# A change to a kernel

A Trainium2 kernel in Tile for eight cores. Each change is traced through the code before it is run; then its result is given, and at the end why.

## The reference

~~~python
import jax, jax.numpy as jnp
from jax import lax
import numpy as np
D_MODEL = 1024
BATCH = 1
SEQ = 1024
DEPTH = 1
CONV_WIDTH = D_MODEL // 2
RWKV_WIDTH = D_MODEL - CONV_WIDTH
RWKV_HEAD = 64
RWKV_HEADS = RWKV_WIDTH // RWKV_HEAD
CONV_K = 31
DECAY_LORA = 64
A_LORA = 64
GATE_LORA = 160
D_FF = 2816
FFN_CONV_K = 3
N_RWKV_IN = 3 * RWKV_WIDTH + DECAY_LORA + A_LORA + GATE_LORA
N_IN = 2 * CONV_WIDTH + N_RWKV_IN
RWKV_SPLITS = (RWKV_WIDTH, 2 * RWKV_WIDTH, 3 * RWKV_WIDTH,
               3 * RWKV_WIDTH + DECAY_LORA, 3 * RWKV_WIDTH + DECAY_LORA + A_LORA)
RMS_EPS = 1e-6
LN_EPS = 1e-5
LNX_EPS = 64e-5
kernel_name = 'hymba_conformer_rwkv7_convffn_adaln'
def rms_norm(x, g):
    xf = x.astype(jnp.float32)
    y = xf * lax.rsqrt(jnp.mean(xf * xf, axis=-1, keepdims=True) + RMS_EPS)
    return (y * g.astype(jnp.float32)).astype(x.dtype)
def layer_norm(x, eps):
    xf = x.astype(jnp.float32)
    mu = jnp.mean(xf, axis=-1, keepdims=True)
    d = xf - mu
    return d * lax.rsqrt(jnp.mean(d * d, axis=-1, keepdims=True) + eps)
def causal_dwconv(x, w, b):
    K, C = w.shape
    y = lax.conv_general_dilated(x, w[:, None, :].astype(x.dtype), window_strides=(1,),
                                 padding=[(K - 1, 0)],
                                 dimension_numbers=('NWC', 'WIO', 'NWC'),
                                 feature_group_count=C)
    return y + b
def wkv7_scan(r, decay, k, v, kk, a):
    B, T, H, N = r.shape
    def step(S, inp):
        r_t, w_t, k_t, v_t, kk_t, a_t = inp
        s_kk = jnp.einsum('bhij,bhj->bhi', S, kk_t)
        S = (S * w_t[:, :, None, :] - s_kk[..., None] * (a_t * kk_t)[:, :, None, :]
             + v_t[..., None] * k_t[:, :, None, :])
        return S, jnp.einsum('bhij,bhj->bhi', S, r_t)
    xs = tuple(jnp.moveaxis(z.astype(jnp.float32), 1, 0) for z in (r, decay, k, v, kk, a))
    S0 = jnp.zeros((B, H, N, N), jnp.float32)
    _, ys = lax.scan(step, S0, xs)
    return jnp.moveaxis(ys, 0, 1)
def token_mix(h, w_in, conv_dw_w, conv_dw_b, conv_ln_g, conv_ln_b, rwkv_mu, w0, w2,
              a0, a2, g2, k_k, k_a, r_k, lnx_g, lnx_b, w_out):
    B, T, _ = h.shape
    f32 = jnp.float32
    p = h @ w_in
    p_conv, p_rw = p[..., :2 * CONV_WIDTH], p[..., 2 * CONV_WIDTH:]
    u, u_gate = jnp.split(p_conv, 2, axis=-1)
    u = u * jax.nn.sigmoid(u_gate)
    u = causal_dwconv(u, conv_dw_w, conv_dw_b)
    u = jax.nn.silu((layer_norm(u, LN_EPS) * conv_ln_g + conv_ln_b).astype(h.dtype))
    prev = jnp.pad(p_rw, ((0, 0), (1, 0), (0, 0)))[:, :-1]
    p_rw = p_rw + (prev - p_rw) * rwkv_mu
    r, k, v, wd, ad, gd = jnp.split(p_rw, RWKV_SPLITS, axis=-1)
    w_log = -jax.nn.softplus(-(w0 + jnp.tanh(wd) @ w2).astype(f32)) - 0.5
    decay = jnp.exp(-jnp.exp(w_log))
    a = jax.nn.sigmoid(a0 + ad @ a2)
    g = jax.nn.sigmoid(gd) @ g2
    heads = lambda z: z.reshape(B, T, RWKV_HEADS, RWKV_HEAD)
    kk = heads(k * k_k).astype(f32)
    kk = kk / jnp.maximum(jnp.sqrt(jnp.sum(kk * kk, axis=-1, keepdims=True)), 1e-12)
    k = k * (1.0 + (a - 1.0) * k_a)
    rh, kh, vh = heads(r), heads(k), heads(v)
    y = wkv7_scan(rh, heads(decay), kh, vh, kk, heads(a))
    y = layer_norm(y, LNX_EPS).reshape(B, T, RWKV_WIDTH) * lnx_g + lnx_b
    bonus = jnp.sum((rh * kh * r_k).astype(f32), axis=-1, keepdims=True) * vh.astype(f32)
    y = ((y + bonus.reshape(B, T, RWKV_WIDTH)) * g).astype(h.dtype)
    return jnp.concatenate([u, y], axis=-1) @ w_out
def channel_mix(h, w_up, ffn_dw_w, ffn_dw_b, w_down):
    z = causal_dwconv(h @ w_up, ffn_dw_w, ffn_dw_b)
    z_gate, z_val = jnp.split(z, 2, axis=-1)
    return (jax.nn.silu(z_gate) * z_val) @ w_down
def setup_float32(seed: int = 0) -> dict:
    key = jax.random.key(0)
    ks = jax.random.split(key, 32)
    L = DEPTH
    nrm = lambda k, shape, s: jax.random.normal(k, shape, jnp.float32) * s
    return {
        'x': nrm(ks[0], (BATCH, SEQ, D_MODEL), 1.0),
        'c': nrm(ks[1], (BATCH, D_MODEL), 1.0),
        'ada_w': nrm(ks[2], (L, D_MODEL, 6 * D_MODEL), 0.5 * D_MODEL ** -0.5),
        'ada_b': nrm(ks[3], (L, 6 * D_MODEL), 0.02),
        'mix_pre_g': 1.0 + nrm(ks[4], (L, D_MODEL), 0.05),
        'mix_post_g': 1.0 + nrm(ks[5], (L, D_MODEL), 0.05),
        'w_in': nrm(ks[6], (L, D_MODEL, N_IN), D_MODEL ** -0.5),
        'conv_dw_w': nrm(ks[7], (L, CONV_K, CONV_WIDTH), CONV_K ** -0.5),
        'conv_dw_b': nrm(ks[8], (L, CONV_WIDTH), 0.02),
        'conv_ln_g': 1.0 + nrm(ks[9], (L, CONV_WIDTH), 0.05),
        'conv_ln_b': nrm(ks[10], (L, CONV_WIDTH), 0.02),
        'rwkv_mu': jax.random.uniform(ks[11], (L, N_RWKV_IN), jnp.float32),
        'w0': jax.random.uniform(ks[12], (L, RWKV_WIDTH), jnp.float32, minval=-5.0, maxval=1.0),
        'w2': nrm(ks[13], (L, DECAY_LORA, RWKV_WIDTH), 0.5 * DECAY_LORA ** -0.5),
        'a0': nrm(ks[14], (L, RWKV_WIDTH), 0.5),
        'a2': nrm(ks[15], (L, A_LORA, RWKV_WIDTH), 0.5 * A_LORA ** -0.5),
        'g2': nrm(ks[16], (L, GATE_LORA, RWKV_WIDTH), GATE_LORA ** -0.5),
        'k_k': 0.85 + nrm(ks[17], (L, RWKV_WIDTH), 0.05),
        'k_a': 1.0 + nrm(ks[18], (L, RWKV_WIDTH), 0.05),
        'r_k': nrm(ks[19], (L, RWKV_HEADS, RWKV_HEAD), 0.1),
        'lnx_g': 1.0 + nrm(ks[20], (L, RWKV_WIDTH), 0.05),
        'lnx_b': nrm(ks[21], (L, RWKV_WIDTH), 0.02),
        'w_out': nrm(ks[22], (L, D_MODEL, D_MODEL), D_MODEL ** -0.5),
        'ffn_pre_g': 1.0 + nrm(ks[23], (L, D_MODEL), 0.05),
        'ffn_post_g': 1.0 + nrm(ks[24], (L, D_MODEL), 0.05),
        'w_up': nrm(ks[25], (L, D_MODEL, 2 * D_FF), D_MODEL ** -0.5),
        'ffn_dw_w': nrm(ks[26], (L, FFN_CONV_K, 2 * D_FF), FFN_CONV_K ** -0.5),
        'ffn_dw_b': nrm(ks[27], (L, 2 * D_FF), 0.02),
        'w_down': nrm(ks[28], (L, D_FF, D_MODEL), D_FF ** -0.5),
    }
def reference_float32(x, c, ada_w, ada_b, mix_pre_g, mix_post_g, w_in, conv_dw_w, conv_dw_b,
              conv_ln_g, conv_ln_b, rwkv_mu, w0, w2, a0, a2, g2, k_k, k_a, r_k,
              lnx_g, lnx_b, w_out, ffn_pre_g, ffn_post_g, w_up, ffn_dw_w, ffn_dw_b,
              w_down):
    for l in range(DEPTH):
        mod = jax.nn.silu(c) @ ada_w[l] + ada_b[l]
        sh_m, sc_m, gt_m, sh_f, sc_f, gt_f = jnp.split(mod[:, None, :], 6, axis=-1)
        h = rms_norm(x, mix_pre_g[l]) * (1.0 + sc_m) + sh_m
        m = token_mix(h, w_in[l], conv_dw_w[l], conv_dw_b[l], conv_ln_g[l], conv_ln_b[l],
                      rwkv_mu[l], w0[l], w2[l], a0[l], a2[l], g2[l], k_k[l], k_a[l],
                      r_k[l], lnx_g[l], lnx_b[l], w_out[l])
        x = x + gt_m * rms_norm(m, mix_post_g[l])
        h = rms_norm(x, ffn_pre_g[l]) * (1.0 + sc_f) + sh_f
        f = channel_mix(h, w_up[l], ffn_dw_w[l], ffn_dw_b[l], w_down[l])
        x = x + gt_f * rms_norm(f, ffn_post_g[l])
    return x
_drawn_inputs = setup_float32
def setup_float32(seed=0):
    import zlib
    import numpy as np
    out = dict(_drawn_inputs(seed))
    spreads = {}
    factors = {'mix_pre_g': 2.736,
     'mix_post_g': 3.394,
     'conv_dw_b': 7.297,
     'conv_ln_g': 15.844,
     'conv_ln_b': 38.348,
     'w2': 4.748,
     'k_k': 34.796,
     'k_a': 4.057,
     'lnx_g': 19.837,
     'lnx_b': 52.64,
     'ffn_pre_g': 2.963,
     'ffn_post_g': 4.189,
     'ffn_dw_b': 7.504}
    for name, (base, spread) in spreads.items():
        noise = np.random.default_rng([zlib.crc32(name.encode()), seed]).standard_normal(out[name].shape)
        drawn = base * np.exp(spread * noise) if base else spread * noise
        out[name] = __import__('jax').numpy.asarray(drawn.astype(out[name].dtype))
    for name, factor in factors.items():
        out[name] = (out[name] * factor).astype(out[name].dtype)
    return out
def setup_inputs():
    return {k: jnp.asarray(v).astype(jnp.bfloat16) for k, v in setup_float32(0).items()}
def reference(**inputs):
    out = reference_float32(**{k: v.astype(jnp.float32) for k, v in inputs.items()})
    return jax.tree.map(lambda v: v.astype(jnp.bfloat16), out)
~~~

## The kernel

This version passes the check below. Parts that the changes do not touch are left out, as marked.

~~~python
import numpy as np
import ml_dtypes
import concourse.tile as tile
import concourse.bass as bass
from concourse import mybir
from concourse.libnrt import PhysicalAddress
from concourse.replica_groups import get_dma_mask_from_physical, logical_to_physical_core_id
BF = mybir.dt.bfloat16
F32 = mybir.dt.float32
AF = mybir.ActivationFunctionType
OP = mybir.AluOpType
A8 = ("core_a", "core_b", "hbm")
GROUP = [list(range(8))]
NT = 22
HALF = 11
LOG2 = 0.6931471805599453
def input_shard_spec():
    return {"ada_w": (None, A8, None), "c": (None, A8)}
def _consts():
    p = np.arange(128)
    s = p % 64
    t = np.arange(64)
# ... lines 23 to 35 left out
def kernel(tc, ins, outs):
    nc = tc.nc
    out = outs[0]
    V, S, G, T = nc.vector, nc.scalar, nc.gpsimd, nc.tensor
    NOSYNC = mybir.DependencyInfo(mybir.DependencyClass.NoSync, mybir.DependencyReason.DATA)
    after = {}
    class Ordered:
        def __init__(self, eng, key):
            self.eng, self.key = eng, key
        def __getattr__(self, name):
            f = getattr(self.eng, name)
            def call(*a, **kw):
                r = f(*a, **kw)
                if self.key in after:
                    tc.add_manual_dep(r.ins, after[self.key].ins.name, NOSYNC, reason="order")
                return r
            return call
    V, T, S = Ordered(V, "V"), Ordered(T, "T"), Ordered(S, "S")
    SYNC = mybir.DependencyInfo(mybir.DependencyClass.Sync, mybir.DependencyReason.DATA)
    const_np = _consts()
    const_d = nc.inline_tensor(const_np, name="kconst")
    flag_d = nc.inline_tensor(np.tile(np.array([[0, 1, 1, 1, 1, 1, 1, 1]], np.float32), (128, 1)), name="kflag")
# ... lines 58 to 62 left out
    PSB = {"A": 2, "Y": 2, "U": 1, "B": 3}
    def PS(shape=(128, 512), dt=F32, tag="A"):
        return ps_p.tile(list(shape), dt, tag=tag, bufs=PSB[tag], name="ps_" + tag)
    def mm(o, l, r, start=True, stop=True, **kw):
        return T.matmul(o, lhsT=l, rhs=r, start=start, stop=stop, **kw)
    def bc(ap, n):
        return ap.unsqueeze(2).broadcast_to([ap.shape[0], ap.shape[1], n])
    cst = big_p.tile([128, const_np.shape[1]], BF, name="cst")
# ... lines 71 to 78 left out
    colA = big_p.tile([128, 128], F32, name="colA")
    colE = big_p.tile([128, 64], F32, name="colE")
    colC = big_p.tile([128, 136], F32, name="colC")
    colD = big_p.tile([128, 64], F32, name="colD")
    xT = big_p.tile([128, 8, 128], BF, name="xT")
    modR = big_p.tile([128, 32], F32, name="modR")
    wout = big_p.tile([128, 8, 1024], BF, tag="wout", name="wout")
    uyT = big_p.tile([128, 8, 128], BF, name="uyT")
    win = big_p.tile([128, 8, 2848], BF, tag="regA", name="win")
    ada_r = big_p.tile([128, 8, 2, 512], BF, tag="regB", name="ada_r")
    diag = big_p.tile([128, 4, 31, 128], BF, tag="regC", name="diag")
# ... lines 90 to 93 left out
    def t1k(shape=(128, 512), dt=BF):
        cnt[0] += 1
        return w.tile(list(shape), dt, tag="t1k", bufs=7, name=f"t1k_{cnt[0]}")
    def t2k(shape=(128, 512), dt=F32):
        cnt[0] += 1
        return w.tile(list(shape), dt, tag="t2k", bufs=6, name=f"t2k_{cnt[0]}")
# ... lines 100 to 102 left out
    ccol = w.tile([128, 1], BF, name="ccol")
# ... lines 104 to 110 left out
    flagt = w.tile([128, 8], F32, name="flagt")
    nc.scalar.dma_start(out=flagt[:], in_=flag_d[:, :])
    rA = w.tile([128, 128], BF, name="rA")
    rE = w.tile([64, 128], BF, name="rE")
    rB = w.tile([128, 128], BF, name="rB")
    rC = w.tile([128, 128], BF, name="rC")
    rD = w.tile([64, 128], BF, name="rD")
# ... lines 118 to 120 left out
    def rows(ap):
        return ap.rearrange("(r c) -> r c", c=128)
    small = []
    rowpos = {}
    def load_rows(t, tl, pos, name, n, src):
        rowpos[name] = (t, pos)
        small.append((tl[pos:pos + n, :], src))
        return pos + n
# ... lines 129 to 133 left out
    w2a2 = w.tile([128, 512], BF, name="w2a2")
    w0a0 = w.tile([1, 2, 512], BF, name="w0a0")
# ... lines 136 to 147 left out
    g2a = w.tile([128, 512], BF, name="g2a")
    g2b = w.tile([32, 512], BF, name="g2b")
    small.append((g2a[:], ins["g2"][0, 0:128, :]))
    small.append((g2b[:], ins["g2"][0, 128:160, :]))
    fw = ins["ffn_dw_w"][0].rearrange("k (j c) -> (k j) c", c=128)
    small.append((rC[:], fw[0:128, :]))
# ... lines 154 to 156 left out
    def cA(name, i=0):
        return cAr(name, 1, i)
    def cAr(name, n, i=0):
        t, q = rowpos[name]
        return (colA if t == "A" else colE)[:, q + i:q + i + n]
    def do_small(n):
        for _ in range(n):
            if small:
                o, i = small.pop(0)
                nc.sync.dma_start(out=o, in_=i)
    wv = ins["w_in"][0].rearrange("(k p) n -> p k n", p=128)
    bulk = []
    def crit():
        return tc.high_priority(offset=4000)
    def bulk_dma(o, i, depth=3):
        d = nc.sync.dma_start(out=o, in_=i)
        if len(bulk) >= depth:
            tc.add_manual_dep(d.ins, bulk[-depth].ins.name, SYNC, reason="pace")
        if bulk:
            tc.add_manual_dep(d.ins, bulk[-1].ins.name, NOSYNC, reason="order")
        bulk.append(d)
        return d
    RW = 1024
# ... lines 180 to 195 left out
    def load_up(t0, n, tag, hold=None, a0=0, a1=99, tl=None):
        if tl is None:
            tl = big_p.tile([128, 8, 2, n * 128], BF, tag=tag, name=f"wup{t0}")
        for a in range(a0, min(a1, n), 2):
            b = min(a + 2, n)
            for gv in range(2):
                base = gv * 2816 + t0 * 128
                d = bulk_dma(tl[:, :, gv, a * 128:b * 128], wuv[:, :, base + a * 128:base + b * 128])
                if hold is not None and a == a0:
                    tc.add_manual_dep(d.ins, hold.ins.name, SYNC, reason="hold")
# ... lines 206 to 208 left out
    ev1 = w.tile([128, 8, 16], F32, name="ev1")
    ev2 = w.tile([128, 8, 32], F32, name="ev2")
    mnR = w.tile([128, 8, 128], BF, name="mnR")
    stR = w.tile([128, 8, 64], BF, name="stR")
    cctx = tc.collective(replica_groups=GROUP, shared_outs=[ev1[:], ev2[:], mnR[:], stR[:]], sems=4)
    cc = cctx.__enter__()
    epsc = w.tile([128, 4], F32, name="epsc")
# ... lines 216 to 219 left out
    mhalf = w.tile([128, 1], F32, name="mhalf")
    V.memset(mhalf[:], -0.5)
    eps6 = big_p.tile([128, 1], F32, name="eps6")
    V.memset(eps6[:], 1e-6)
    def sigmoid_steps(dst, src, tmp, post_bias=None):
        S.activation(tmp, src, AF.Exp, scale=-1.0)
        S.activation(tmp, tmp, AF.Ln, bias=1.0)
        if post_bias is None:
            return S.activation(dst, tmp, AF.Exp, scale=-1.0)
        return S.activation(dst, tmp, AF.Exp, scale=-1.0, bias=post_bias)
    cf = w.tile([128, 4], F32, name="cf")
    V.tensor_scalar(cf[:, 0:1], ccol[:], -40.0, None, OP.max)
    sigmoid_steps(cf[:, 1:2], cf[:, 0:1], cf[:, 2:3])
    csb = w.tile([128, 1], BF, name="csb")
# ... lines 234 to 237 left out
    mine1 = w.tile([128, 16], F32, name="mine1")
    V.tensor_copy(mine1[:], pm[:])
    cc.remote_dma_broadcast_einops(ev1[:], mine1[:], remote_sem=cc.sems[0], repeat="R p f -> S p R f")
    cc.wait_inc(cc.sems[0], 16, acquire=[ev1[:]])
    def cols(dst, src, n, on_act=False):
        pt = PS((128, 128), BF)
        T.transpose(pt[:, 0:n], src[0:n, :], ident[0:n, 0:n])
        if on_act:
            S.activation(dst[:, 0:n], pt[:, 0:n], AF.Copy)
        else:
            V.tensor_copy(dst[:, 0:n], pt[:, 0:n])
    def keep_warm(src, n):
        pw_ = PS()
        for _ in range(n):
            mm(pw_[:], ones, src)
# ... lines 253 to 255 left out
    ss = w.tile([128, 4], F32, name="ss")
    rst = w.tile([128, 4], F32, name="rst")
    flag = w.tile([128, 1], F32, name="flag")
# ... lines 259 to 277 left out
    colB = w.tile([128, 128], BF, name="colB")
    cols(colB, rB, 124, True)
    keep_warm(xn[:, 0:512], 3)
    modM = w.tile([128, 16], F32, name="modM")
    s1 = w.tile([128, 8], F32, name="s1")
    shf = w.tile([128, 8], F32, name="shf")
    hT = w.tile([128, 8, 160], BF, name="hT")
# ... lines 285 to 297 left out
    omu = w.tile([128, 15], F32, name="omu")
    V.tensor_scalar(omu[:], cAr("mu", 15), -1.0, 1.0, OP.mult, OP.add)
    def mkdiag(j):
        for a, b in ((0, 16), (16, 31)):
            G.tensor_tensor(diag[:, j, a:b, :], ident.unsqueeze(1).broadcast_to([128, b - a, 128]),
                            bc(colB[:, 0:124].rearrange("p (k j) -> p k j", j=4)[:, a:b, j], 128), OP.mult)
    for j in range(3):
        mkdiag(j)
    def proj(po, c0, m):
        for k in range(8):
            mm(po, win[:, k, c0:c0 + m], hT[:, k, :], start=(k == 0), stop=(k == 7))
    def shift(dst, po, mi, m=128):
        tmp = w.tile([128, 128], F32, tag="sht", bufs=3, name="sht")
        S.activation(tmp[0:m, :], po[0:m, 32:160], AF.Identity, scale=omu[0:m, mi:mi + 1])
        V.scalar_tensor_tensor(dst, po[0:m, 31:159], cA("mu", mi)[0:m, :], tmp[0:m, :], OP.mult, OP.add)
    rs = w.tile([128, 4, 128], BF, name="rs")
    ks = w.tile([128, 4, 128], BF, name="ks")
    vs = w.tile([128, 4, 128], BF, name="vs")
    def rkv_p(c0, h2, tag="A"):
        pp = PS((128, 2, 160), tag=tag)
        for i in range(2):
            proj(pp[:, i, :], c0 + (h2 * 2 + i) * 128, 128)
        return pp
    def rkv_s(pp, dst, m0, h2):
        for i in range(2):
            j = h2 * 2 + i
            shift(dst[:, j, :], pp[:, i, :], m0 + j)
    def rkv(dst, c0, m0, h2, tag="A"):
        rkv_s(rkv_p(c0, h2, tag), dst, m0, h2)
    uT = w.tile([128, 4, 160], BF, name="uT")
    pconv = PS((128, 4, 128), tag="Y")
    def u_proj_p(j, tag="A"):
        pu = PS((128, 2, 160), tag=tag)
        proj(pu[:, 0, :], j * 128, 128)
        proj(pu[:, 1, :], 512 + j * 128, 128)
        return pu
    def u_proj_s(j, pu):
        ug = w.tile([128, 160], F32, tag="ugt", bufs=3, name="ug")
        V.tensor_scalar(ug[:], pu[:, 1, :], -40.0, None, OP.max)
        us = w.tile([128, 160], F32, tag="ugt", bufs=3, name="us")
        sigmoid_steps(us[:], ug[:], ug[:])
        V.tensor_tensor(uT[:, j, :], pu[:, 0, :], us[:], OP.mult)
    uc = w.tile([128, 4, 128], BF, name="uc")
    def conv(j, q):
        for kk in range(8 * q, min(8 * q + 8, 31)):
            mm(pconv[:, j, :], diag[:, j, kk, :], uT[:, j, 2 + kk:2 + kk + 128], start=(kk == 0), stop=(kk == 30))
        if q == 3:
            S.activation(uc[:, j, :], pconv[:, j, :], AF.Identity, bias=cA("conv_dw_b", j))
# ... lines 346 to 354 left out
    scm = w.tile([128, 512], BF, name="scm")
    V.memset(scm[:], 1.0)
    V.memset(scm[:].rearrange("p (a b) -> p a b", b=64)[:, :, 0:1], 0.0)
    Eex = w.tile([128, 8, 65], BF, name="Eex")
    V.memset(Eex[:, :, 0:1], 1.0)
    Einv = w.tile([128, 4, 128], BF, name="Einv")
    Pend = w.tile([128, 8], F32, name="Pend")
# ... lines 362 to 365 left out
    at = w.tile([128, 4, 128], BF, tag="at", bufs=1, name="at")
    kkn = t1k((128, 4, 128))
    bb = t1k((128, 4, 128))
    gd0 = w.tile([128, 128], F32, name="gd0")
    gd1 = w.tile([128, 128], F32, name="gd1")
    QR = [w.tile([128, 8, 64], BF, name=f"QR{q}") for q in range(2)]
    Bc = w.tile([128, 8, 64], BF, name="Bc")
    km = w.tile([128, 4, 128], BF, tag="km", bufs=1, name="km")
    k2 = w.tile([128, 4, 128], BF, name="k2")
    Kc = w.tile([128, 8, 64], BF, name="Kc")
    Bh = w.tile([128, 8, 64], BF, name="Bh")
    Kh = w.tile([128, 8, 64], BF, name="Kh")
    vc = w.tile([128, 4, 128], BF, tag="vc", bufs=1, name="vc")
    DiagP = w.tile([128, 8, 64], BF, name="DiagP")
    def v8(t):
        return t[:].rearrange("p a (c i) -> p (a c) i", c=2)
    with crit():
# ... lines 383 to 396 left out
        for j in range(4):
            mm(pw[:, j, :], w0a0[0:1, 0, j * 128:(j + 1) * 128], ones[0:1, :], start=True, stop=False)
            mm(pw[:, j, :], w2a2[0:64, j * 128:(j + 1) * 128], lorb[0:64, :], start=False, stop=True)
        V.tensor_scalar(zw[:], pw[:], -40.0, None, OP.max)
        sigmoid_steps(zw[:], zw[:], zw[:], post_bias=mhalf[:])
        pa = PS((128, 4, 128))
        for j in range(4):
            mm(pa[:, j, :], w0a0[0:1, 1, j * 128:(j + 1) * 128], ones[0:1, :], start=True, stop=False)
            mm(pa[:, j, :], w2a2[64:128, j * 128:(j + 1) * 128], lorb[64:128, :], start=False, stop=True)
        V.tensor_scalar(za[:], pa[:], -40.0, None, OP.max)
        V.tensor_tensor_scan(cum[:], scm[:], zw[:].rearrange("p a b -> p (a b)"), 0.0, OP.mult, OP.add)
# ... lines 408 to 429 left out
    oka = w.tile([128, 4], F32, name="oka")
# ... lines 431 to 436 left out
    HC = [(h, c) for h in range(8) for c in range(2)]
    def ro(h):
        return slice(64 * (h % 2), 64 * (h % 2) + 64)
    def co(c):
        return slice(64 * c, 64 * c + 64)
    def mb(m, n=4):
        return m.unsqueeze(1).broadcast_to([128, n, m.shape[1]])
    def tile2(name, shape=(128, 4, 64), tag=None):
        return [w.tile(list(shape), BF, tag=f"{tag or name}_{e}", bufs=1, name=f"{name}_{e}") for e in range(2)]
    def half(tag="A", dt=F32):
        return PS((128, 4, 64), dt, tag=tag)
    Dm, Om, DT = tile2("Dm"), tile2("Om"), tile2("DT")
    RB, KQ, RK = tile2("RB"), tile2("KQ"), tile2("RK")
# ... lines 450 to 466 left out
    def f_m0():
        pm2 = PS((128, 32), tag="U")
        for j in range(32):
            mm(pm2[:, j:j + 1], ada[:, 2048 + j * 128:2048 + (j + 1) * 128], csb[:])
        mine2 = w.tile([128, 32], F32, name="mine2")
        V.tensor_copy(mine2[:], pm2[:])
        cc.remote_dma_broadcast_einops(ev2[:], mine2[:], remote_sem=cc.sems[3], repeat="R p f -> S p R f")
        cc.wait_inc(cc.sems[3], 16, acquire=[ev2[:]])
    after["T"] = pA_mm
    f_m0()
    load_up(0, 4, "regB")
    for j in range(2):
        u_proj_s(j, pus[j])
    for j in range(2, 4):
        u_proj_s(j, u_proj_p(j))
    mkdiag(3)
    rkv(rs, RW, 0, 0)
    rkv(rs, RW, 0, 1)
    after.clear()
    regA = load_up(4, 11, "regA", a1=4)
    RHS = w.tile([128, 8, 128], BF, tag="m2k", bufs=3, name="RHS")
    Vt = w.tile([128, 8, 64], BF, name="Vt")
    Bn = w.tile([128, 8, 64], BF, name="Bn")
    Kn = w.tile([128, 8, 64], BF, name="Kn")
    def tok_major(dst, src_of, scale=None, eng="s"):
        pt = PS((128, 4, 128), BF, tag="U")
        for j in range(4):
            T.transpose(pt[:, j, :], src_of(j), ident)
        i = pt[:].rearrange("p j (e k) -> p (j e) k", e=2)
        if scale is not None:
            S.activation(dst, i, AF.Copy, scale=scale)
        elif eng == "s":
            S.activation(dst, i, AF.Copy)
        else:
            V.tensor_copy(dst, i)
    def masked(dst, src, q, mk):
        for e in range(2):
            pg = half()
            for j in range(4):
                for c in range(2):
                    mm(pg[co(c), j, :], src[ro(e), 2 * j + c, :], QR[q][ro(e), 2 * j + c, :])
            S.activation(dst[e][:], pg[:], AF.Copy)
            G.tensor_tensor(dst[e][:], dst[e][:], mb(mk), OP.mult)
    def f_k2():
        for j in range(4):
            S.activation(km[:, j, :], at[:, j, :], AF.Identity, scale=cA("k_a", j), bias=oka[:, j:j + 1])
    def f_k3():
        V.tensor_tensor(k2[:], km[:], ks[:], OP.mult)
        V.tensor_tensor(Kc[:], v8(k2), v8(Einv), OP.mult)
        G.tensor_tensor(Kh[:], Kc[:], bc(Pend[:], 64), OP.mult)
    def f_v():
        pvm = PS(tag="U")
        mm(pvm[:], bones, vs[:].rearrange("p a b -> p (a b)"))
        V.scalar_tensor_tensor(vc[:].rearrange("p a b -> p (a b)"), pvm[:], -1.0 / 64,
                               vs[:].rearrange("p a b -> p (a b)"), OP.mult, OP.add)
        tok_major(Vt[:], lambda j: vc[:, j, :])
    def f_kq():
        for e in range(2):
            pg = half("U")
            for j in range(4):
                for c in range(2):
                    mm(pg[co(c), j, :], Kc[ro(e), 2 * j + c, :], QR[0][ro(e), 2 * j + c, :])
            V.tensor_tensor(KQ[e][:], pg[:], mb(mG2[:, 0:64]), OP.mult)
    def f_q():
        tok_major(RHS[:, :, 0:64], lambda j: QR[0][:, 2 * j:2 * j + 2, :].rearrange("p a b -> p (a b)"))
    def f_r():
        V.tensor_tensor(QR[1][:], v8(rs), Eex[:, :, 1:65], OP.mult)
        masked(RB, Bc, 1, mG1[:, 64:128])
    def f_rk():
        masked(RK, Kc, 1, mG2[:, 64:128])
    def f_bn():
        tok_major(Bn[:], lambda j: Bh[:, 2 * j:2 * j + 2, :].rearrange("p a b -> p (a b)"), scale=-1.0)
        tok_major(Kn[:], lambda j: Kh[:, 2 * j:2 * j + 2, :].rearrange("p a b -> p (a b)"))
    def f_kv():
        pkv = PS((128, 8, 64), tag="U")
        for h, c in HC:
            mm(pkv[co(c), h, :], KQ[h % 2][co(c), h // 2, :], Vt[co(c), h, :])
        S.activation(RHS[:, :, 64:128], pkv[:], AF.Copy)
    gs0 = t1k((128, 128))
    gs1 = t1k((128, 128))
    gg = w.tile([128, 4, 128], BF, name="gg")
    rk = w.tile([128, 4, 128], BF, tag="km", bufs=1, name="rk")
    brk = w.tile([128, 4, 128], BF, name="brk")
    A1 = w.tile([128, 4, 128], BF, tag="at", bufs=1, name="A1")
    A2 = w.tile([128, 4, 128], BF, tag="vc", bufs=1, name="A2")
    def f_g1():
        V.tensor_scalar(gd0[:], gd0[:], -40.0, None, OP.max)
        sigmoid_steps(gs0[:], gd0[:], gd0[:])
        V.tensor_scalar(gd1[0:32, :], gd1[0:32, :], -40.0, None, OP.max)
        sigmoid_steps(gs1[0:32, :], gd1[0:32, :], gd1[0:32, :])
    def f_g2():
        pgt = PS((128, 4, 128))
        for j in range(4):
            mm(pgt[:, j, :], g2a[:, j * 128:(j + 1) * 128], gs0[:], start=True, stop=False)
            mm(pgt[:, j, :], g2b[:, j * 128:(j + 1) * 128], gs1[0:32, :], start=False, stop=True)
        S.activation(gg[:], pgt[:], AF.Copy)
    def f_b1():
        V.tensor_tensor(rk[:], rs[:], k2[:], OP.mult)
        for j in range(4):
            V.tensor_scalar(brk[:, j, :], bones, cA("r_k", j), None, OP.mult)
    def f_b2():
        pb = PS((128, 4, 128))
        for j in range(4):
            mm(pb[:, j, :], brk[:, j, :], rk[:, j, :])
        V.tensor_tensor(A2[:], pb[:], vs[:], OP.mult)
    def f_b3():
        G.tensor_tensor(A2[:], A2[:], bc(cAr("lnx_b", 4), 128), OP.add)
        G.tensor_tensor(A2[:], A2[:], gg[:], OP.mult)
    def f_b4():
        for j in range(4):
            S.activation(A1[:, j, :], gg[:, j, :], AF.Copy, scale=cA("lnx_g", j))
    mub = t1k((128, 128), F32)
    ud = w.tile([128, 4, 128], BF, name="ud")
    usq = t1k((128, 4, 128))
    ur = t1k((128, 128), F32)
    ul = t2k((128, 4, 128))
    ulc = t2k((128, 4, 128))
    def f_c1():
        pmu = PS((128, 128))
        for j in range(4):
            mm(pmu[:], ones, uc[:, j, :], start=(j == 0), stop=(j == 3))
        S.activation(mub[:], pmu[:], AF.Copy, scale=1.0 / 512)
    def f_c2():
        V.tensor_tensor(ud[:], uc[:], mub[:].unsqueeze(1).broadcast_to([128, 4, 128]), OP.subtract)
    vr = []
    def f_c3():
        V.tensor_tensor(usq[:], ud[:], ud[:], OP.mult)
        pvr = PS((128, 128), tag="U")
        vr.append(pvr)
        for j in range(4):
            mm(pvr[:], ones, usq[:, j, :], start=(j == 0), stop=(j == 3))
    def f_c3b():
        S.activation(ur[:], vr[0][:], AF.Ln, scale=1.0 / 512, bias=epsc[:, 1:2])
        after["S"] = S.activation(ur[:], ur[:], AF.Exp, scale=-0.5)
    def f_c4():
        V.tensor_tensor(ul[:], ud[:], ur[:].unsqueeze(1).broadcast_to([128, 4, 128]), OP.mult)
    def f_c5():
        for j in range(4):
            V.tensor_scalar(ul[:, j, :], ul[:, j, :], cA("conv_ln_g", j), cA("conv_ln_b", j), OP.mult, OP.add)
            if j % 2:
                V.tensor_scalar(ulc[:, j - 1:j + 1, :], ul[:, j - 1:j + 1, :], -40.0, None, OP.max)
    def f_c6():
        for h in (slice(0, 2), slice(2, 4)):
            after["S"] = sigmoid_steps(ulc[:, h, :], ulc[:, h, :], ulc[:, h, :])
    def f_c7():
        for h in (slice(0, 2), slice(2, 4)):
            V.tensor_tensor(uyT[:, h, :], ul[:, h, :], ulc[:, h, :], OP.mult)
    gtg = big_p.tile([128, 8], F32, name="gtg")
    s2 = big_p.tile([128, 8], F32, name="s2")
    gfc = big_p.tile([128, 8], F32, name="gfc")
    shB = big_p.tile([128, 8, 128], BF, name="shB")
    gfr = big_p.tile([128, 1024], BF, name="gfr")
    dgs = t2k((128, 8, 128), BF)
    def f_m1():
        cols(colC, rC, 128)
        ptD = PS((128, 64), BF)
        T.transpose(ptD[:, 0:64], rD[0:64, :], ident[0:64, 0:64])
        V.tensor_copy(colD[:], ptD[:])
        V.tensor_copy(colC[:, 128:132], colD[:, 0:4])
    def f_m2():
        V.tensor_reduce(modR[:], ev2[:].rearrange("p r f -> p f r"), mybir.AxisListType.X, OP.add)
        V.tensor_tensor(modR[:], modR[:], cAr("ada_b", 32, 16), OP.add)
        V.tensor_tensor(gtg[:], modR[:, 0:8], cAr("mix_post_g", 8), OP.mult)
        V.scalar_tensor_tensor(s2[:], modR[:, 16:24], 1.0, cAr("ffn_pre_g", 8), OP.add, OP.mult)
        V.tensor_tensor(gfc[:], modR[:, 24:32], colD[:, 48:56], OP.mult)
        G.tensor_tensor(dgs[:], mb(ident, 8), bc(gfc[:], 128), OP.mult)
        G.tensor_copy(shB[:], bc(modR[:, 8:16], 128))
    def f_m3():
        pgf = [PS(tag=t) for t in "UY"]
        for q in range(2):
            for k in range(4):
                mm(pgf[q][:, k * 128:(k + 1) * 128], ones, dgs[:, 4 * q + k, :])
        return pgf
    def f_x():
        ptx = PS((128, 8, 128), BF)
        for k in range(8):
            T.transpose(ptx[:, k, :], xo[:, k * 128:(k + 1) * 128], ident)
        S.activation(xT[:], ptx[:], AF.Copy)
    urgent = [f_k2, f_k3, f_q, f_v, f_kq, f_kv, f_bn]
    convs = [lambda j=j, q=q: conv(j, q) for j in range(4) for q in range(4)]
    fillers = [f_g1] + convs[0:4] + [f_r, f_rk, f_b1] + convs[4:8]
    post = [convs[8:9], convs[9:10], convs[10:11], convs[11:12] + [f_g2], convs[12:13], convs[13:14] + [f_b4]]
    def f_y(c):
        pR = half("B")
        for h in range(8):
            mm(pR[ro(h), h // 2, :], XQ(h)[co(c)], RB[h % 2][co(c), h // 2, :])
        for h in range(8):
            mm(pYc[c][ro(h), h // 2, :], Vt[co(c), h, :], RK[h % 2][co(c), h // 2, :], start=(h < 2), stop=False)
            loc = mm(pYc[c][ro(h), h // 2, :], XV(h)[co(c)], RB[h % 2][co(c), h // 2, :], start=False, stop=False)
        rh = V.tensor_tensor(RhT[c][:], pR[:], chk(QR[1][:], c), OP.add)
        tc.add_manual_dep(rh.ins, loc.ins.name, SYNC, reason="row tiles")
    def fill(n=1):
        for _ in range(n):
            if fillers:
                fillers.pop(0)()
    def step(lhs, rhs, fins, nfill=1):
        with crit():
            step_(lhs, rhs, fins)
            if urgent:
                urgent.pop(0)()
        fill(nfill)
    def step_(lhs, rhs, fins):
        for e in range(2):
            po = half("B")
            STEP[0] += 1
            for j in range(4):
                for c in range(2):
                    mm(po[co(c), j, :], lhs[e][co(c), j, :], rhs[e][co(c), j, :])
            for f in fins:
                f(e, po)
    STEP = [0]
    def s_copy(dst):
        return lambda e, po: S.activation(dst[e][:], po[:], AF.Copy)
    def v_copy(dst):
        return lambda e, po: V.tensor_copy(dst[e][:], po[:])
    def v_add(dst, prev):
        return lambda e, po: V.tensor_tensor(dst[e][:], po[:], prev(e), OP.add)
    D2, D2T, P1T, D4, P2T = (tile2(x) for x in ("D2", "D2T", "P1T", "D4", "P2T"))
    late2 = lambda x, t: tile2(x, tag=t)
    pv = lambda t: (lambda e: t[e][:])
    step(DT, Dm, [s_copy(D2)])
    step(Dm, DT, [s_copy(D2T)])
    step(D2, P0T, [v_add(P1T, pv(P0T))])
    step(D2T, D2, [s_copy(D4)])
    step(D4, P1T, [v_add(P2T, pv(P1T))], 2)
    Em, ET, F0T = tile2("Em"), tile2("ET"), late2("F0T", "Dm")
    step(Om, P2T, [v_add(F0T, lambda e: mb(ist)), s_copy(ET)])
    step(P2T, Om, [s_copy(Em)])
    E2, E2T, F1T, E4, F2T = (late2(*a) for a in (("E2", "D2"), ("E2T", "D2T"), ("F1T", "P1T"), ("E4", "D4"), ("F2T", "P0T")))
    step(ET, Em, [s_copy(E2)])
    step(Em, ET, [v_copy(E2T)])
    step(E2, F0T, [v_add(F1T, pv(F0T))])
    step(E2T, E2, [s_copy(E4)])
    X0 = tile2("X0", (128, 4, 128))
    X = tile2("X", (128, 4, 128))
    def prod2(lhs, rhs, dst):
        with crit():
            prod2_(lhs, rhs, dst)
    def prod2_(lhs, rhs, dst):
        for e in range(2):
            po = PS((128, 4, 128), tag="B")
            for j in range(4):
                for c in range(2):
                    mm(po[co(c), j, :], lhs[e][co(c), j, :], rhs(e, j)[co(c)])
            if e == 0:
                S.activation(dst[e][:], po[:], AF.Copy)
            else:
                V.tensor_copy(dst[e][:], po[:])
    prod2(P2T, lambda e, j: RHS[:, 2 * j + e, :], X0)
    step(E4, F1T, [v_add(F2T, pv(F1T))])
    prod2(F2T, lambda e, j: X0[e][:, j, :], X)
    XQ = lambda h: X[h % 2][:, h // 2, 0:64]
    XV = lambda h: X[h % 2][:, h // 2, 64:128]
    def chk(t, c):
        return t.rearrange("p (j c) k -> p j c k", c=2)[:, :, c, :]
    def mmd(o, l, r, **kw):
        for q in range(2):
            last = mm(o[64 * q:64 * q + 64], l, r, **kw)
        return last
    Mm, Nm = late2("Mm", "Em"), late2("Nm", "ET")
    MTd = w.tile([128, 4, 64], BF, name="MTd")
    with crit():
        pMT = half("B")
        for h in range(8):
            mm(pMT[ro(h), h // 2, :], Bn[co(0), h, :], XQ(h)[co(0)])
        V.tensor_tensor(MTd[:], pMT[:], chk(DiagP[:], 0), OP.add)
        for c in (1, 0):
            pMN = PS((128, 2, 4, 64), tag="B")
            for h in range(8):
                mm(pMN[ro(h), 0, h // 2, :], XQ(h)[co(c)], Bn[co(c), h, :])
            for h in range(8):
                mm(pMN[ro(h), 1, h // 2, :], Kn[co(c), h, :], Vt[co(c), h, :], start=True, stop=False)
                mm(pMN[ro(h), 1, h // 2, :], Bn[co(c), h, :], XV(h)[co(c)], start=False, stop=True)
            V.tensor_tensor(Mm[c][:], pMN[:, 0, :, :], chk(DiagP[:], c), OP.add)
            S.activation(Nm[c][:], pMN[:, 1, :, :], AF.Copy)
    mnS = w.tile([128, 8, 128], BF, tag="m2k", bufs=3, name="mnS")
    def par(t, e):
        return t.rearrange("p (j e) k -> p j e k", e=2)[:, :, e, :]
    with crit():
        for e in range(2):
            pc = PS((128, 4, 128), tag="B")
            for j in range(4):
                mmd(pc[:, j, 0:64], MTd[ro(e), j, :], Mm[1][ro(e), j, :])
                mmd(pc[:, j, 64:128], Mm[1][ro(e), j, :], Nm[0][ro(e), j, :], start=True, stop=False)
                mmd(pc[:, j, 64:128], ist[ro(e), :], Nm[1][ro(e), j, :], start=False, stop=True)
            if e == 0:
                S.activation(par(mnS[:], e), pc[:], AF.Copy)
            else:
                mn_done = V.tensor_copy(par(mnS[:], e), pc[:])
    cc.remote_dma_broadcast_einops(mnR[:], mnS[:], remote_sem=cc.sems[1], rearrange="R p S f -> S p R f")
    cc.wait_inc(cc.sems[1], 16, acquire=[mnR[:]])
    fill(99)
    RhT = late2("RhT", "DT")
    stS = w.tile([128, 8, 64], BF, name="stS")
    G.memset(stS[:, 0, :], 0.0)
    with crit():
        after["V"] = V.tensor_copy(stS[:, 1, :], mnR[:, 0, 64:128])
    for r in range(1, 7):
        with crit():
            pst = PS((128, 64), tag="B")
            after["T"] = mmd(pst[:], mnR[0:64, r, 0:64], stS[0:64, r, :])
            after["V"] = V.tensor_tensor(stS[:, r + 1, :], pst[:], mnR[:, r, 64:128], OP.add)
        for f in post[r - 1]:
            f()
    cc.remote_dma_broadcast_einops(stR[:], stS[:], remote_sem=cc.sems[2], rearrange="R p S f -> S p R f")
    cc.wait_inc(cc.sems[2], 16, acquire=[stR[:]])
    cctx.__exit__(None, None, None)
    for f in (f_m1, f_b2, convs[14], convs[15], f_m2, f_x):
        f()
    pYc = [PS((128, 4, 64), tag="Y") for _ in range(2)]
    f_y(0)
    f_y(1)
    with crit():
        f_c1()
    pO = [PS((128, 4, 128), tag="B") for _ in range(2)]
    def wout_u():
        for h in range(2):
            for i in range(8):
                for k in (2 * h, 2 * h + 1):
                    mm(pO[i // 4][:, i % 4, :], wout[:, k, i * 128:(i + 1) * 128], uyT[:, k, :], start=False, stop=(k == 3 and i % 4 == 3))
    pyv, yos, yrs = [], [], []
    def y_state():
        pS1 = half()
        S1T = w.tile([128, 4, 64], BF, tag="sht", bufs=3, name="S1T")
        for h in range(8):
            after["T"] = mm(pS1[ro(h), h // 2, :], Mm[0][ro(h), h // 2, :], stR[ro(h), h, :])
        warm(3)
        st_in = V.tensor_tensor(S1T[:], pS1[:], Nm[0][:], OP.add)
        f_c3()
        for c in range(2):
            for h in range(8):
                st = stR[ro(h), h, :] if c == 0 else S1T[ro(h), h // 2, :]
                after["T"] = mm(pYc[c][ro(h), h // 2, :], st, RhT[c][ro(h), h // 2, :], start=False, stop=(h >= 6))
        for c in range(2):
            ysq = w.tile([128, 4, 64], BF, tag="ugt", bufs=3, name=f"ysq{c}")
            after["S"] = S.activation(ysq[:], pYc[c][:], AF.Square)
            if c == 0:
                f_c3b()
            pyv.append(half())
            after["T"] = mm(pyv[c][:].rearrange("p a b -> p (a b)"), bones, ysq[:].rearrange("p a b -> p (a b)"))
            yos.append(w.tile([128, 4, 64], BF, tag="sht", bufs=3, name=f"yo{c}"))
            V.tensor_tensor(yos[c][:], pYc[c][:], A1[:, :, 64 * c:64 * c + 64], OP.mult)
        return st_in
    def y_rms():
        for c in range(2):
            yr = t1k((128, 4, 64), F32)
            S.activation(yr[:], pyv[c][:], AF.Ln, scale=1.0 / 64, bias=epsc[:, 2:3])
            yrs.append(t1k((128, 4, 64)))
            after["S"] = S.activation(yrs[c][:], yr[:], AF.Exp, scale=-0.5)
    def y_out():
        for c in range(2):
            cs = slice(64 * c, 64 * c + 64)
            yd = t1k((128, 4, 64))
            V.tensor_tensor(yd[:], yos[c][:], yrs[c][:], OP.mult)
            V.tensor_tensor(uyT[:, 4:8, cs], yd[:], A2[:, :, cs], OP.add)
            for i in range(8):
                for k in range(4, 8):
                    last = mm(pO[i // 4][:, i % 4, cs], wout[:, k, i * 128:(i + 1) * 128], uyT[:, k, cs], start=(k == 4 and i % 4 == 0 and c == 0), stop=False)
        return last
    def warm(n):
        pkw = PS(tag="B")
        for _ in range(n):
            mm(pkw[:], ones, cst[:, 0:512])
    with crit():
        f_c2()
        st_in = y_state()
        pgf = f_m3()
        warm(6)
        f_c4()
        f_b3()
        y_rms()
        f_c5()
        yo_mm = y_out()
        f_c6()
        f_c7()
    for q in range(2):
        S.activation(gfr[:, q * 512:(q + 1) * 512], pgf[q][:], AF.Copy)
    after["T"] = yo_mm
    wout_u()
    after.clear()
    load_up(4, 11, "regA", st_in, 4, 99, regA)
    load_up(15, 7, "regC")
    p1.__exit__(None, None, None)
    p2 = tc.sbuf_pool(name="p2", bufs=1)
    w2p = p2.__enter__()
    wdn = w2p.tile([128, NT, 1024], BF, name="wdn")
    for q in range(0, NT, 2):
        bulk_dma(wdn[:, q:q + 2, :], wdv[:, q:q + 2, :])
    gat = big_p.tile([128, 8, 1024], BF, tag="wout", name="gat")
    zh = w2p.tile([128, 9, 48], BF, name="zh")
    hz = w2p.tile([128, 9, 16], BF, name="hz")
    for z in (zh, hz):
        V.memset(z[:, 0, :], 0.0)
    cctx2 = tc.collective(replica_groups=GROUP, shared_outs=[zh[:], hz[:]], sems=2)
    cc2 = cctx2.__enter__()
    def tsum(dst, parts, eps):
        ps = PS((128, 128))
        for k in range(8):
            mm(ps[:], ones, parts(k), start=(k == 0), stop=(k == 7))
        tmp = w2p.tile([128, 128], F32, tag="rs", bufs=2, name="rs")
        S.activation(tmp[:], ps[:], AF.Ln, scale=1.0 / 1024, bias=eps)
        return S.activation(dst[:], tmp[:], AF.Exp, scale=-0.5)
    def over4(t):
        return t[:].unsqueeze(1).broadcast_to([128, 4, 128])
    msq = [w2p.tile([128, 4, 128], BF, tag=f"tb{q}", name=f"msq{q}") for q in range(2)]
    S.activation(msq[0][:], pO[0][:], AF.Square)
    S.activation(msq[1][:], pO[1][:], AF.Square)
    mr = w2p.tile([128, 128], BF, name="mr")
    mg = [w2p.tile([128, 4, 128], BF, name=f"mg{q}") for q in range(2)]
    for q in (1, 0):
        V.tensor_tensor(mg[q][:], pO[q][:], bc(gtg[:, 4 * q:4 * q + 4], 128), OP.mult)
    tsum(mr, lambda k: msq[k // 4][:, k % 4, :], eps6[:])
    keep_warm(msq[1][:].rearrange("p a b -> p (a b)"), 6)
    x2T = w2p.tile([128, 8, 128], BF, name="x2T")
    xsq = w2p.tile([128, 8, 128], BF, tag="ta0", name="xsq")
    for q in range(2):
        sl = slice(4 * q, 4 * q + 4)
        V.tensor_tensor(mg[q][:], mg[q][:], over4(mr), OP.mult)
        V.tensor_tensor(x2T[:, sl, :], mg[q][:], xT[:, sl, :], OP.add)
        if q == 0:
            S.activation(xsq[:, sl, :], x2T[:, sl, :], AF.Square)
        else:
            V.tensor_tensor(xsq[:, sl, :], x2T[:, sl, :], x2T[:, sl, :], OP.mult)
    xrb = w2p.tile([128, 128], BF, name="xrb")
    xg = w2p.tile([128, 8, 128], BF, tag="ta1", name="xg")
    for k in range(8):
        V.tensor_scalar(xg[:, k, :], x2T[:, k, :], s2[:, k:k + 1], None, OP.mult)
    rs_exp = tsum(xrb, lambda k: xsq[:, k, :], eps6[:])
    keep_warm(xsq[:, 4:8, :].rearrange("p a b -> p (a b)"), 5)
    pre = S.preload_act_table_set("silu_and_others")
    tc.add_manual_dep(pre.ins, rs_exp.ins.name, NOSYNC, reason="order")
    x2 = w2p.tile([128, 1024], BF, name="x2")
    def final_rows():
        ptx2 = PS((128, 8, 128), BF, tag="U")
        for k in range(8):
            T.transpose(ptx2[:, k, :], x2T[:, k, :], ident)
        S.activation(x2[:], ptx2[:].rearrange("p a b -> p (a b)"), AF.Copy)
    h2T = w2p.tile([128, 8, 130], BF, name="h2T")
    for q in range(2):
        sl = slice(4 * q, 4 * q + 4)
        V.tensor_tensor(xg[:, sl, :], xg[:, sl, :], over4(xrb), OP.mult)
        after["V"] = V.tensor_tensor(h2T[:, sl, 2:130], xg[:, sl, :], shB[:, sl, :], OP.add)
    after.clear()
    hl = w2p.tile([128, 8, 2], BF, name="hl")
    with crit():
        V.tensor_copy(hl[:], h2T[:, :, 128:130])
        cc2.remote_dma_broadcast_einops(hz[:, 1:9, :], hl[:].rearrange("p a b -> p (a b)"), remote_sem=cc2.sems[1],
                                        repeat="R p f -> S p R f")
    cc2.wait_inc(cc2.sems[1], 16, acquire=[hz[:]])
    for r in range(8):
        G.memset(gat[:, r, :], 0.0)
    act = w2p.tile([128, NT, 128], BF, name="act")
    cva = w2p.tile([128, 2, NT, 128], BF, name="cva")
    zl = w2p.tile([128, 2, 12, 2], BF, name="zl")
    def fw_col(tap, tl):
        q = tap * 44 + tl
        return colC[:, q:q + 1]
    def fb_col(tl):
        return colD[:, 4 + tl:5 + tl]
    pD = [PS(tag="B") for _ in range(2)]
    def down(k, qs=(0, 1)):
        for q in qs:
            mm(pD[q][:], act[:, k, :], wdn[:, k, q * 512:(q + 1) * 512], start=(k == 0), stop=(k == NT - 1))
    def halo_send():
        with crit():
            cc2.remote_dma_broadcast_einops(zh[:, 1:9, :], zl[:].rearrange("p a b c -> p (a b c)"),
                                            remote_sem=cc2.sems[0], repeat="R p f -> S p R f")
        cc2.wait_inc(cc2.sems[0], 16, acquire=[zh[:]])
    def halo():
        zp = w2p.tile([128, 2, 12, 2], F32, name="zp")
        V.tensor_copy(zp[:].rearrange("p a b c -> p (a b c)"), zh[:, bass.ds(pid_v, 1), :].rearrange("p a b -> p (a b)"))
        pr = w2p.tile([128, 2, 12, 2], F32, name="pr")
        V.tensor_copy(pr[:], cva[:, :, 0:12, 0:2])
        cw = colC[:, 0:132].rearrange("p (t g m) -> p t g m", t=3, g=2)[:, :, :, 0:12]
        tmpa = w2p.tile([128, 2, 12, 2], F32, name="tmpa")
        tmpb = w2p.tile([128, 2, 12], F32, name="tmpb")
# ... lines 943 to 946 left out
        sgh = w2p.tile([128, 12, 2], F32, name="sgh")
# ... lines 948 to 951 left out
    for gi, (g0, g1) in enumerate(groups):
        n = g1 - g0
        e = 0 if gi < 3 else 2
        W = 128 + e
        for gv in range(2):
# ... lines 957 to 975 left out
            else:
                zt = w2p.tile([128, n, W], BF, tag="zt", bufs=3, name="zt")
                S.activation(zt[:], pz[:], AF.Copy)
                if e == 0:
                    V.tensor_copy(zl[:, gv, g0:g1, :], zt[:, :, 126:128])
                cs = []
                for tap in (1, 0):
                    cs.append(w2p.tile([128, n, W], BF, tag=f"c{tap}", bufs=2, name=f"c{tap}"))
# ... lines 984 to 994 left out
        sg = w2p.tile([128, 4, 128], BF, tag="sg", bufs=2, name="sg")
# ... lines 996 to 1013 left out
    tc.add_manual_dep(pre.ins, last_silu.ins.name, NOSYNC, reason="order")
# ... lines 1015 to 1017 left out
    fs = w2p.tile([128, 4], F32, name="fs")
    fj = w2p.tile([128, 512], BF, tag="tb0", name="fj")
    pg = [w2p.tile([128, 512], F32, tag=f"ta{q}", name=f"pg{q}") for q in range(2)]
# ... lines 1021 to 1027 left out
    fr = w2p.tile([128, 1], F32, name="fr")
    S.activation(fr[:], fs[:, 3:4], AF.Exp, scale=-0.5)
    QS = [slice(q * 256, (q + 1) * 256) for q in range(4)]
# ... lines 1031 to 1060 left out
~~~

## The check

Each version is built for the chip and then run in the instruction-level simulator with its race detector on. The run must end, and the outputs must be finite and agree with the reference within bounds. A version can fail by a data race, a semaphore race, a deadlock, NaN or inf, wrong values, a read of memory that it has not written, or a refusal by the build. The simulator fills memory that was never written with NaN and refuses most reads of bytes that still belong to an earlier tile. Tile gives a tile its slot at its first write; tiles of one tag take their slots in the order in which the code first writes them, while other ready work may be reordered; a deadlock over slots is found when the kernel is built.

## Change 1, to the kernel above

~~~diff
--- before.py
+++ after.py
@@ -557,8 +557,9 @@
     def f_g2():
         pgt = PS((128, 4, 128))
         for j in range(4):
-            mm(pgt[:, j, :], g2a[:, j * 128:(j + 1) * 128], gs0[:], start=True, stop=False)
-            mm(pgt[:, j, :], g2b[:, j * 128:(j + 1) * 128], gs1[0:32, :], start=False, stop=True)
+            mm(pgt[:, j, :], g2a[:, j * 128:(j + 1) * 128], gs0[:], start=(j == 0), stop=False)
+        for j in range(4):
+            mm(pgt[:, j, :], g2b[:, j * 128:(j + 1) * 128], gs1[0:32, :], start=False, stop=(j == 3))
         S.activation(gg[:], pgt[:], AF.Copy)
     def f_b1():
         V.tensor_tensor(rk[:], rs[:], k2[:], OP.mult)
@@ -638,14 +639,14 @@
                 mm(pgf[q][:, k * 128:(k + 1) * 128], ones, dgs[:, 4 * q + k, :])
         return pgf
     def f_x():
-        ptx = PS((128, 8, 128), BF)
+        ptx = PS((128, 8, 128), BF, tag="Y")
         for k in range(8):
             T.transpose(ptx[:, k, :], xo[:, k * 128:(k + 1) * 128], ident)
-        S.activation(xT[:], ptx[:], AF.Copy)
+        return ptx
     urgent = [f_k2, f_k3, f_q, f_v, f_kq, f_kv, f_bn]
     convs = [lambda j=j, q=q: conv(j, q) for j in range(4) for q in range(4)]
-    fillers = [f_g1] + convs[0:4] + [f_r, f_rk, f_b1] + convs[4:8]
-    post = [convs[8:9], convs[9:10], convs[10:11], convs[11:12] + [f_g2], convs[12:13], convs[13:14] + [f_b4]]
+    fillers = [f_g1] + convs[0:4] + [f_r, f_b1, f_rk, f_b2, f_g2] + convs[4:8]
+    post = [convs[8:9], convs[9:10] + [f_b3], convs[10:11] + [f_m1], convs[11:12], convs[12:13], convs[13:14] + [f_b4]]
     def f_y(c):
         pR = half("B")
         for h in range(8):
@@ -771,7 +772,7 @@
     cc.remote_dma_broadcast_einops(stR[:], stS[:], remote_sem=cc.sems[2], rearrange="R p S f -> S p R f")
     cc.wait_inc(cc.sems[2], 16, acquire=[stR[:]])
     cctx.__exit__(None, None, None)
-    for f in (f_m1, f_b2, convs[14], convs[15], f_m2, f_x):
+    for f in (convs[14], convs[15], f_m2):
         f()
     pYc = [PS((128, 4, 64), tag="Y") for _ in range(2)]
     f_y(0)
@@ -831,7 +832,8 @@
         f_c2()
         st_in = y_state()
         pgf = f_m3()
-        warm(6)
+        ptx = f_x()
+        warm(5)
         f_c4()
         f_b3()
         y_rms()
@@ -839,6 +841,7 @@
         yo_mm = y_out()
         f_c6()
         f_c7()
+    S.activation(xT[:], ptx[:], AF.Copy)
     for q in range(2):
         S.activation(gfr[:, q * 512:(q + 1) * 512], pgf[q][:], AF.Copy)
     after["T"] = yo_mm
~~~

### Trace

1. The diff, hunk by hunk.
 - `f_g2`: the four matmuls on `g2a` now come first, with `start=(j == 0)`. The four on `g2b` follow, with `stop=(j == 3)`. It touches one bank, `pgt` (tag A).
 - `f_x`: `ptx` moves from tag A to tag Y, and the copy to `xT` is replaced by `return ptx`.
 - `fillers` gains `f_b2` and `f_g2` and swaps `f_b1` with `f_rk`. `post` gains `f_b3` (index 1) and `f_m1` (index 2) and loses `f_g2`.
 - The list after the collective's exit becomes `(convs[14], convs[15], f_m2)`.
 - In the late crit block, `ptx = f_x()` and `warm(5)` replace `warm(6)`; the following `f_c4()` and `f_b3()` are context lines.
 - `S.activation(xT[:], ptx[:], AF.Copy)` is added after that block.

2. `f_g2`. `pgt` is 4×128 fp32 = 2048 bytes, exactly one bank, and all 128 output partitions are written. Does dropping start for j = 1..3 lose anything? The Trainium skill's PSUM page says that a first matmul with the start flag clears the bits over the whole bank and every quadrant written. At j = 0, columns 0..127 are overwritten and set, and the bits of 128..511 are clear. At j = 1, columns 128..255 find clear bits and overwrite; j = 3 does the same at 384..511. The second loop then finds set bits everywhere and adds. The sums are right. The stop flag has no effect on the data. Closed.

3. Order of the fillers. Each `step` pops one `urgent` and then fills.
 - Step 1: `f_k2`, then `f_g1`. Step 2: `f_k3`, conv 0. Step 3: `f_q`, conv 1. Step 4: `f_v`, conv 2.
 - Step 5 (fills 2): `f_kq`, then conv 3 and `f_r`. Step 6: `f_kv`, then `f_b1`. Step 7: `f_bn`, then `f_rk`. Step 8: `f_b2`. Step 9: `f_g2`. Then conv(1, 0) onward, the rest by `fill(99)`.
 
 Are the inputs there? `f_b1` reads `k2`, written in `f_k3` at step 2. `f_b2` reads `brk` and `rk` from step 6. `f_g2` reads `gs0` and `gs1` from step 1. Every producer precedes its reader.

4. Slots of the bufs=1 tags. `rk` shares tag `km` with `km`, whose last printed reader is `V.tensor_tensor(k2[:], km[:], ks[:], OP.mult)` at step 2, before `rk` is written at step 6. `A2` shares tag `vc`; `vc` is last read by the transposes of `f_v` at step 4, and `A2` is first written at step 8. `A1` (tag `at`) still comes in `post[5]`. The PSUM tiles `pb` and `pgt` use tag A with two slots, and each is released by one evacuation. No cycle appears.

5. `post`, run by hand.
 - r = 1 runs conv(2, 0).
 - r = 2 runs conv(2, 1) and `f_b3`. `A2` and `gg` exist from steps 8 and 9, so its first read is of written data. The operations are on GpSimd over SBUF tiles only, which is legal.
 - r = 3 runs conv(2, 2) and `f_m1`. `colC` and `colD` are written here, well before `f_m2` reads `colD[:, 48:56]`.
 - r = 6 runs conv(3, 1) and `f_b4`, which reads `gg`.
 
 Convs 14 and 15 remain in the list after the collective. All sixteen convs are issued once: 0..7 in the fillers, 8..13 in `post`, 14 and 15 there.

6. `ptx` on tag Y. Its size is 8×128×2 = 2048 bytes, one bank. Y has two slots, and its printed tiles are first written in the order `pconv`, `pYc[0]`, `pYc[1]`, `pgf[1]`, `ptx`. Could this lock? `pYc[1]` needs `pconv` released, and `pconv`'s last reader is conv 15's activation, before `f_y`. `pgf[1]` needs `pYc[0]` free; its last reader is the multiply into `yos[0]`. `ptx` needs `pYc[1]` free; its last reader is the multiply into `yos[1]`, in `y_state`, before `f_x`. Those multiplies need `A1` and a `sht` slot, and nothing that comes after `f_x`. The slots come free, so no printed edge closes a cycle.

7. The copy to `xT`. `xT` is a `big_p` tile and is next read in `V.tensor_tensor(x2T[:, sl, :], mg[q][:], xT[:, sl, :], OP.add)`. The copy stands before it in the code and before `p1.__exit__`, and Tile tracks the dependency. The transposes have unit step and an even count, and fill all of `ptx` before the ScalarE read. One fewer `warm` matmul changes a scratch bank only. Closed.

8. How often does each moved helper run? `f_m1`: once, removed from the late list. `f_b2`: once, removed likewise. `f_g2`: once, removed from `post[3]`. `f_x`: once. `f_b3`: called in `post[1]`, and the late block still has `f_c4()` then `f_b3()` as unchanged context. So it runs twice.

9. Is `f_b3` idempotent? Its lines are `G.tensor_tensor(A2[:], A2[:], bc(cAr("lnx_b", 4), 128), OP.add)` and `G.tensor_tensor(A2[:], A2[:], gg[:], OP.mult)`, both in place. After `f_b2`, A2 = b, where b is the bonus. The first call gives (b + l)·g, the value the reference wants. The second gives ((b + l)·g + l)·g. Nothing rewrites `A2` between the calls: `f_b2` now runs once, in the fillers, before both.

10. Does the wrong value get out? `y_out` does `V.tensor_tensor(uyT[:, 4:8, cs], yd[:], A2[:, :, cs], OP.add)`, after the second `f_b3`. The error is g·((b + l)·g − b) per element. It vanishes only for special values of g.
 For size: `lnx_b` has spread 0.02·52.64 ≈ 1.05. `mix_pre_g` of about 2.7 makes r, k and v each about 2 to 3. The sum over 64 channels with `r_k` spread 0.1 is then about 5, and b is of order 10. g has spread about 0.5, from 160 sigmoids near 0.5 against weights of 160^-0.5. The error is thus several units, against a main term of about 20·0.5 = 10.
 That is tens of percent of the RWKV half of the input to `w_out`. The rms norm afterwards rescales but does not remove an error in direction, and it enters the residual through `mg`, with `mix_post_g` near 3.4.

11. Could the doubled call fail in another way first? Both calls are on GpSimd on the same tile, and Tile orders the writes through the tracked accesses. All values stay finite: about 10, times g, plus l, times g. No read precedes its write, and no new operand puts GpSimd on PSUM.

12. Weighing. The hunks on `f_g2`, the Y slot of `ptx`, the moved `f_m1` and `f_b2`, and the late `xT` copy all close. The one fault is certain on every schedule: bias and gate are applied twice to `A2`, which gives a finite but materially different output. `load_up`, `halo` and `_consts` are partly left out and do not bear on this. The forecast is wrong values.

Verdict before the run: it gives wrong values (chance of passing: 3 in 100).

### Result

The version gave wrong values.

~~~text
AssertionError: relative error 5.058774e-01 > 2e-2
assert 0.5058774295582747 < 0.02
~~~

## Trying a fix

Steps 8 to 10 found this fault: `f_b3` runs in `post` at r = 2 and again after `f_c4()`, so `A2` becomes ((b + l)·g + l)·g. That accounts for the relative error 5.058774e-01 against the bound 2e-2. The repair has to leave one call; the patch keeps the moved one.

~~~diff
--- before.py
+++ after.py
@@ -836,5 +836,4 @@
         warm(5)
         f_c4()
-        f_b3()
         y_rms()
         f_c5()
~~~

With the late call gone, `A2` gets bias and gate once, after `f_b2` and `f_g2` in the fillers and before `y_out` reads it. No slot, bank or semaphore count changes. The risk is a second fault behind the wrong values, such as the order of the `Y` slots or the early `f_m1`; but the build and the run ended with only a numeric mismatch, and the flags of `f_g2` check out, so a pass is likely. Chance of passing: 93 in 100.

The patched version passed the check.

The pass confirms that one call of `f_b3` in `post` suffices; the patched version was not run on a chip. The patch cures the fault, adds no order and gives up no part of the change: only the leftover late call goes. It shows the remaining hunks passing together, `f_g2`'s flags and the moved fillers included, though none was tested alone. No other printed place doubles a moved helper.

## Why change 1 failed

The deciding rule comes from the code: an in-place add and multiply is not idempotent, so each fill of `A2` allows one call of `f_b3`. Before the change the late call was the only one, after `f_b2` in the list behind the collective and `f_g2` in `post`. A chip would compute the same wrong values, so it is harmed too.

The trace in hindsight. The forecast was right. Step 8 decided it, by counting the calls of every moved helper, and the algebra of step 9 recomputes. The filler order of step 3 recounts: `f_b2` at step 8, `f_g2` at step 9, before `post`. Step 10 rested on rough guesses of r, k, v and g; 0.02·52.64 ≈ 1.05 is right, and the result fits "tens of percent". The patched version keeps every other hunk: the start flags of step 2, the fillers of steps 3 and 4, `f_b3` and `f_m1` in `post` from step 5, `ptx` on tag Y and the late `xT` copy.

To carry over. When a change moves a helper whose in-place update gives another value if it is repeated, count its remaining calls, unchanged context lines of the diff included, and check that each call is preceded by its own fresh fill of the buffer.
